# A change to a kernel

A Trainium2 kernel in Tile. Each change is traced through the code before it is run; then its result is given, and at the end why.

## The inputs

From the reference program:

~~~python
D_MODEL = 1024
BATCH = 1
SEQ = 512
DEPTH = 1
HEAD_DIM = 64
MEM_LEN = 256
GRID_W = 64
NA_HEADS = D_MODEL // (2 * HEAD_DIM)
NA_WIN_ROWS = 8
NA_WIN_COLS = 16
DIL_PAIRS = ((128, 1), (512, 4), (2048, 16))
DIL_GROUPS = len(DIL_PAIRS)
DIL_HEADS_PER_GROUP = D_MODEL // (4 * HEAD_DIM)
DIL_HEADS = DIL_GROUPS * DIL_HEADS_PER_GROUP
DIL_BLOCK = 128
MEM_HEADS = 4
T5_BUCKETS = 32
T5_MAX_DIST = 1024
N_GROUPS = 4
EXPERTS_PER_GROUP = 8
N_EXPERTS = N_GROUPS * EXPERTS_PER_GROUP
TOP_K = 2
D_EXPERT = D_MODEL // 2
MOE_BLOCK = 256
EPS = 1e-6
NEG_INF = -1e30
NA_W = NA_HEADS * HEAD_DIM
DIL_W = DIL_HEADS * HEAD_DIM
DIL_OUT_W = DIL_HEADS_PER_GROUP * HEAD_DIM
MEM_W = MEM_HEADS * HEAD_DIM
IN_COLS = 3 * NA_W + 3 * DIL_W + MEM_W
MIX_W = NA_W + DIL_OUT_W + MEM_W
IN_SPLITS = (NA_W, 2 * NA_W, 3 * NA_W, 3 * NA_W + DIL_W, 3 * NA_W + 2 * DIL_W, 3 * NA_W + 3 * DIL_W)
kernel_name = 'hybrid_natten_dilated_memory_hmoe_encoder'
_drawn_inputs = setup_inputs
def setup_inputs(seed: int = 0) -> dict:
    key = jax.random.key(seed)
    ks = jax.random.split(key, 18)
    f32 = jnp.float32
    def nrm(k, shape, sc):
        return jax.random.normal(k, shape, f32) * sc
    L = DEPTH
    return {
        'x': nrm(ks[0], (BATCH, SEQ, D_MODEL), 1.0),
        'mem': nrm(ks[1], (BATCH, MEM_LEN, D_MODEL), 1.0),
        'g_mix': 1.0 + nrm(ks[2], (L, D_MODEL), 0.02),
        'w_in': nrm(ks[3], (L, D_MODEL, IN_COLS), D_MODEL ** -0.5),
        'qk_gain': 1.0 + nrm(ks[4], (L, 3, 2, HEAD_DIM), 0.02),
        'na_rpb': nrm(ks[5], (L, NA_HEADS, 2 * NA_WIN_ROWS - 1, 2 * NA_WIN_COLS - 1), 0.1),
        't5_table': nrm(ks[6], (T5_BUCKETS, DIL_HEADS), 0.1),
        'g_mem': 1.0 + nrm(ks[7], (L, D_MODEL), 0.02),
        'w_mem_kv': nrm(ks[8], (L, D_MODEL, 2 * MEM_W), D_MODEL ** -0.5),
        'w_out': nrm(ks[9], (L, MIX_W, D_MODEL), MIX_W ** -0.5),
        'g_ffn': 1.0 + nrm(ks[10], (L, D_MODEL), 0.02),
        'w_r1': nrm(ks[11], (L, D_MODEL, N_GROUPS), D_MODEL ** -0.5),
        'b_r1': nrm(ks[12], (L, N_GROUPS), 0.01),
        'w_r2': nrm(ks[13], (L, D_MODEL, N_EXPERTS), D_MODEL ** -0.5),
        'b_r2': nrm(ks[14], (L, N_EXPERTS), 0.01),
        'w1': nrm(ks[15], (L, N_EXPERTS, D_MODEL, D_EXPERT), D_MODEL ** -0.5),
        'w3': nrm(ks[16], (L, N_EXPERTS, D_MODEL, D_EXPERT), D_MODEL ** -0.5),
        'w2': nrm(ks[17], (L, N_EXPERTS, D_EXPERT, D_MODEL), D_EXPERT ** -0.5),
    }
def setup_inputs(seed=0):
    import zlib
    import numpy as np
    out = dict(_drawn_inputs(seed))
    spreads = {}
    factors = {'g_mix': 3.76,
     'qk_gain': 4.464,
     'na_rpb': 2.933,
     't5_table': 3.163,
     'g_mem': 8.0,
     'b_r1': 23.648,
     'b_r2': 31.448,
     'g_ffn': 8.0}
    for name, (base, spread) in spreads.items():
        noise = np.random.default_rng([zlib.crc32(name.encode()), seed]).standard_normal(out[name].shape)
        drawn = base * np.exp(spread * noise) if base else spread * noise
        out[name] = jnp.asarray(drawn.astype(out[name].dtype))
    for name, factor in factors.items():
        out[name] = (out[name] * factor).astype(out[name].dtype)
    return out
~~~

## The kernel

This version passes the check below. Parts that the changes do not touch are left out, as marked.

~~~python
import math
from contextlib import ExitStack
import numpy as np
import concourse.bass as bass
import concourse.tile as tile
from concourse import mybir
from concourse.act_sets import SETS
from concourse.masks import make_identity
from concourse._compat import with_exitstack
F32 = mybir.dt.float32
F32R = mybir.dt.float32r
BF16 = mybir.dt.bfloat16
# ... lines 13 to 22 left out
KT = D // P
# ... lines 24 to 37 left out
def tile_encoder(ctx: ExitStack, tc, x, mem, g_mix, g_mem, g_ffk, w_in, w_kv, w_out, gains,
                 na_tab, dil_tab, w_r, b_r, w1, w3, w2, out):
    nc = tc.nc
    V = nc.vector
# ... lines 42 to 80 left out
    pts, lgs = [0], set()
# ... lines 82 to 124 left out
    def rstd_ops(st):
        return [
            ("V", 0.07, lambda: V.tensor_scalar(st[:, 1], st[:, 0], 1.0 / D, EPS, op0=ALU.mult, op1=ALU.add)),
            ("A", 0.1, lambda: nc.scalar.activation(st[:, 2], st[:, 1], AF.Ln)),
            ("A", 0.1, lambda: nc.scalar.activation(st[:, 2], st[:, 2], AF.Exp, scale=-0.5)),
            ("V", 0.07, lambda: V.tensor_mul(st[:, 3], st[:, 2], st[:, 2])),
            ("V", 0.07, lambda: V.tensor_mul(st[:, 3], st[:, 3], st[:, 1])),
            ("V", 0.07, lambda: V.tensor_scalar(st[:, 3], st[:, 3], -0.5, 1.5, op0=ALU.mult, op1=ALU.add)),
            ("V", 0.07, lambda: V.tensor_mul(st[:, 3], st[:, 3], st[:, 2])),
        ]
    def rstd_end(st):
        for _, _, op in rstd_ops(st):
# ... lines 137 to 140 left out
    for tag in [f"mix{a}{c}" for a in range(3) for c in "hl"] + [f"w{i}" for i in range(4, 2 * NW)] + ["mix3h", "mix3l"]:
# ... lines 142 to 155 left out
    class Group:
# ... lines 157 to 163 left out
        def load(self, parts=1):
            self.raw = granule("g", "wc").rearrange("p a (b c) -> p (a b) c", c=2 * P)
            src = self.src[:, self.col:self.col + 2 * P].rearrange("(k p) c -> p k c", p=P)
            for i in range(0, KT, KT // parts):
                ks = slice(i, i + KT // parts)
                nc.sync.dma_start(self.raw[:, ks], src[:, ks])
# ... lines 170 to 219 left out
    def qk_post(g, a, p, gi, order, rot, fac, dst):
# ... lines 221 to 228 left out
        V.tensor_reduce(w[:, 0], sq.rearrange("p (h d) -> p h d", d=64), axis=AX.X, op=ALU.add)
        while not rows_ready:
            yield
        V.tensor_scalar(w[:, 0], w[:, 0], rr(a), EPS, op0=ALU.mult, op1=ALU.add)
# ... lines 233 to 240 left out
        V.tensor_scalar(w[:, 2], w[:, 2], -0.5, 1.5, op0=ALU.mult, op1=ALU.add)
# ... lines 242 to 275 left out
        yield
        yield
        yield 1
        yield from pt_wait()
        q = pt("vtp")
        for i in range(4):
            nc.tensor.transpose(q[:, i * P:(i + 1) * P], vt[:, i * P:(i + 1) * P], ident)
        yield
        V.tensor_tensor(dst, q.rearrange("p (i c) -> p i c", c=P),
                        fac.unsqueeze(2).to_broadcast([P, 4, P]), op=ALU.mult)
        g.left -= 2
    def logits(qT, kT, q0, ks):
        lg = [bank(f"lg{j}", 1, f"lg{j}") for j in range(2)]
        for k0, n, c0 in ks:
            for j in range(2):
                nc.tensor.matmul(lg[j][:, c0:c0 + n], qT[j * 64:(j + 1) * 64, q0:q0 + P],
                                 kT[j * 64:(j + 1) * 64, k0:k0 + n], start=True, stop=True)
        return lg
    def softmax(lg, bias, lo, hi, pr, st, fill=True):
        if lo and fill:
            nc.gpsimd.memset(pr[:, :, 0:lo], 0.0)
        for j in range(2):
            if bias is not None:
                V.tensor_tensor_reduce(pr[:, j, lo:hi], lg[j][:, lo:hi], bias(j)[:, 0:hi - lo], 1.0, NEG,
                                       ALU.add, ALU.max, st[:, j, 0:1])
            else:
                V.tensor_reduce(st[:, j, 0:1], lg[j][:, lo:hi], axis=AX.X, op=ALU.max)
        V.tensor_scalar_mul(st[:, :, 1], st[:, :, 0], -1.0)
        for j in range(2):
            src = pr[:, j, lo:hi] if bias is not None else lg[j][:, lo:hi]
            nc.scalar.activation(pr[:, j, lo:hi], src, AF.Exp, bias=st[:, j, 1:2], accum_out=st[:, j, 2:3])
    def chunks(hi):
        return [(c, min(P, hi - c)) for c in range(0, hi, P)]
    def transpose_p(pr, cs):
        q = pt("pT")
        for j in range(2):
            for n, (c, w) in enumerate(cs):
                o = (j * len(cs) + n) * P
                nc.tensor.transpose(q[:w, o:o + P], pr[:, j, c:c + w], ident)
        return q
    def evict_p(q, cs):
        m = len(cs)
        sv = r2.tile([P, 4, P], F32, name="pTs", tag="pT", bufs=2)[:, 0:2 * m].rearrange("p (j c) q -> p j c q", c=m)
        qv = q[:, 0:2 * m * P].rearrange("p (j c q) -> p j c q", j=2, c=m)
        if all(w == P for c, w in cs):
            V.tensor_copy(sv, qv)
        else:
            for n, (c, w) in enumerate(cs):
                V.tensor_copy(sv[:w, :, n], qv[:w, :, n])
        return sv
    def pv(acc, sv, v, cs):
        for n, (c, w) in enumerate(cs):
            for j in range(2):
                nc.tensor.matmul(acc[j * 64:(j + 1) * 64, :], v(n, j)[:w, :], sv[:w, j, n, :],
                                 start=(n == 0), stop=(n == len(cs) - 1), skip_group_check=True)
    turn = [0]
    accs = {}
    live = [0]
    def acc_of(g):
        if g not in accs:
            accs[g] = bank("pv", 1, "acc")
        return accs[g]
    def ptile(name):
        live[0] += 1
        return r2.tile([P, 2, 256], F32, name=name, tag="pr", bufs=NPR)
    NPR = 4
    mixh, mixl, mixb = [None] * 8, [None] * 8, {}
    done_last = []
    def mix_tiles(k):
        t = granule("m", "mixm", F32R)
        for i in range(2):
            mixh[k // 2 * 2 + i], mixl[k // 2 * 2 + i] = t[:, 2 * i], t[:, 2 * i + 1]
    def mix_store(k, src, a=None):
        if k < 4:
            if a not in mixb:
                mixb[a] = [r1.tile([P, 4, P], F32R, name="mixb", tag=f"mix{a}{c}") for c in "hl"]
            h, l = [t[:, k] for t in mixb[a]]
        else:
            if mixh[k] is None:
                mix_tiles(k)
# ... lines 356 to 361 stand in the diff
        yield -2
        pr = ptile("pr")
        st = r2.tile([P, 2, 4], F32, name="st", tag="st", bufs=6)
        softmax(lg, bias, lo, hi, pr, st)
        if then:
            then()
        yield
        yield 0
        V.reciprocal(st[:, :, 3], st[:, :, 2])
        for j in range(2):
            V.tensor_scalar_mul(pr[:, j, lo:hi], pr[:, j, lo:hi], st[:, j, 3:4])
        yield
        while not (vready() and turn[0] == g and pts[0] < NPT):
            yield
            yield
        q = transpose_p(pr, chunks(hi))
        live[0] -= 1
        yield 0
        sv = evict_p(q, chunks(hi))
        yield 3
        acc = acc_of(g)
        place = slice(place * P, (place + 1) * P)
        pv(acc[:, place], sv, v, chunks(hi))
        yield
        after(acc, place)
        if last:
            turn[0] += 1
    dt = granule("b", "dt")
    qTd, kTd = {}, {}
    dil = {}
    def dil_unit(hp, g, i, left):
        yield from lg_wait(0, 1)
        if g == 0:
            lo, hi = (64, 256) if i == 0 else (0, 192) if i == 3 else (0, 256)
            ks = [(384, 128, 0), (0, 64, 128)] if i == 3 else [(128 * i + lo, hi - lo, lo)]
            lg = logits(qTd[0][:, hp], kTd[0][:, hp], i * P, ks)
            yield -2
            if hp == 0:
                if i == 0:
                    dil["p"] = granule("m", "dp0")
                pr = dil["p"][:, i].rearrange("p (j c) -> p j c", j=2)
            else:
                if i % 2 == 0:
                    dil["p", i // 2] = r3.tile([P, 2, 2, 256], F32, name="dp0", tag=("qTm", "kvm")[i // 2])
                pr = dil["p", i // 2][:, i % 2]
            dil[hp, 0, i] = (pr, lo, hi)
            softmax(lg, lambda j: dt[:, 2 * hp + j, lo:hi], lo, hi, pr, dil[hp, "st"][:, i, 0], False)
        else:
            lg = [bank(f"lg{j}", 1, f"lg{j}") for j in range(2)]
            for w in range(2):
                for j in range(2):
                    hs = slice(j * 64, (j + 1) * 64)
                    nc.tensor.matmul(lg[j][:, w * P:(w + 1) * P], qTd[w + 1][hs, hp, i * P:(i + 1) * P],
                                     kTd[w + 1][hs, hp, i * P:(i + 1) * P], start=True, stop=True)
            yield -2
            pr = r1.tile([P, 2, 2, P], F32, name="dp1", tag=f"mix{2 * hp + i // 2}{'hl'[i % 2]}")
            dil[hp, 1, i] = pr
            st = dil[hp, "st"][:, i, 1:3]
            for w in range(2):
                for j in range(2):
                    V.tensor_tensor_reduce(pr[:, w, j], lg[j][:, w * P:(w + 1) * P], dt[:, 2 * hp + j, 256 + w * P:384 + w * P],
                                           1.0, NEG, ALU.add, ALU.max, st[:, w, j, 0:1])
            V.tensor_scalar_mul(st[:, :, :, 1], st[:, :, :, 0], -1.0)
            for w in range(2):
                for j in range(2):
                    nc.scalar.activation(pr[:, w, j], pr[:, w, j], AF.Exp, bias=st[:, w, j, 1:2], accum_out=st[:, w, j, 2:3])
        left[0] -= 1
    def dil_merge(hp, box):
        stt = dil[hp, "st"]
        yield
        cl = r2.tile([P, 4, 2, 2, 2], F32, name="cl", tag="nat", bufs=2)
        nat = r2.tile([P, 4, 2, 2, 2], F32, name="nat", tag="nat", bufs=2)
        for w in range(2):
            V.tensor_copy(cl[:, :, :, :, w], stt[:, :, 1:3, :, 2 * w])
        yield
        yield from pt_wait()
        q = pt("sT1")
        for j in range(4):
            nc.tensor.transpose(q[0:8, j * P:(j + 1) * P], cl[:, j].rearrange("p g h w -> p (g h w)"), ident)
        yield
        row = box_v["row"][0:8, :, 0:P]
        V.tensor_copy(row.rearrange("p i (s j) -> p i s j", j=4), q[0:8, :].rearrange("p (j i s) -> p i s j", j=4, i=4))
        yield
        yield from pt_wait()
        q = pt("sT2")
        for i in range(4):
            nc.tensor.transpose(q[:, i * 8:(i + 1) * 8], row[:, i], ident[0:8, 0:8])
        yield
        V.tensor_copy(nat.rearrange("p i g h w -> p (i g h w)"), q[:, 0:32])
        mg = [stt[:, :, 0, :, 0], nat[:, :, 0, :, 0], nat[:, :, 1, :, 0]]
        dg = [stt[:, :, 0, :, 2], nat[:, :, 0, :, 1], nat[:, :, 1, :, 1]]
        w = r2.tile([P, 6, 4, 2], F32, name="mrg", tag="mrg", bufs=2)
        V.tensor_max(w[:, 0], mg[0], mg[1])
        V.tensor_max(w[:, 0], w[:, 0], mg[2])
        for g in range(3):
            V.tensor_sub(w[:, 1 + g], mg[g], w[:, 0])
        nc.scalar.activation(w[:, 1:4], w[:, 1:4], AF.Exp)
        yield
        yield
        V.tensor_mul(w[:, 0], w[:, 1], dg[0])
        for g in (1, 2):
            V.tensor_mul(w[:, 4], w[:, 1 + g], dg[g])
            V.tensor_add(w[:, 0], w[:, 0], w[:, 4])
        V.reciprocal(w[:, 0], w[:, 0])
        for g in range(3):
            V.tensor_mul(w[:, 1 + g], w[:, 1 + g], w[:, 0])
# ... lines 468 to 474 stand in the diff
            nc.tensor.transpose(q[0:4, i * P:(i + 1) * P], al[:, i], ident)
        yield
        row2 = box_v["row"][0:4, :, 0:P]
        V.tensor_copy(row2, q[0:4, :].rearrange("p (s j) -> p j s", j=4))
        yield
        yield from pt_wait()
        q = pt("sT4")
        for j in range(4):
            nc.tensor.transpose(q[:, j * 4:(j + 1) * 4], row2[:, j], ident[0:4, 0:4])
        yield
        acl = r2.tile([P, 4, 2, 2], F32, name="acl", tag="acl", bufs=2)
        V.tensor_copy(acl.rearrange("p j g h -> p (j g h)"), q[:, 0:16])
        box.append((w, acl))
    def dil_pv(hp, g, i, box, turn_of, vready):
        yield 0
        w, acl = box[0]
        h0 = 2 * hp
        if g == 0:
            pr, lo, hi = dil[hp, 0, i]
            for j in range(2):
                V.tensor_scalar_mul(pr[:, j, lo:hi], pr[:, j, lo:hi], w[:, 1, i, j:j + 1])
        else:
            pr = dil[hp, 1, i]
            V.tensor_mul(pr, pr, acl[:, i].unsqueeze(3).to_broadcast([P, 2, 2, P]))
        yield
        while not (vready() and turn[0] == turn_of and pts[0] < NPT):
            yield
            yield
        if g == 0:
            cs = [(64, 64), (P, P)] if i == 0 else chunks(hi)
            q = transpose_p(pr, cs)
        else:
            q = pt("pT")
            for n in range(4):
                nc.tensor.transpose(q[:, n * P:(n + 1) * P], pr[:, n // 2, n % 2], ident)
        yield 0
        sv = evict_p(q, cs if g == 0 else chunks(256))
        yield 3
        acc = acc_of(turn_of)
        if g == 0:
            def v(c, j):
                h = h0 + j
                return box_v["e"][:, hp, j * 64:(j + 1) * 64] if i + c == 4 else box_v["d"][:, i + c, h * 64:(h + 1) * 64]
            pv(acc[:, i * P:(i + 1) * P], sv, v, cs)
        else:
            for w in range(2):
                for j in range(2):
                    o = 256 * (w + 1) + (h0 + j) * 64
                    nc.tensor.matmul(acc[j * 64:(j + 1) * 64, i * P:(i + 1) * P], box_v["d"][:, i, o:o + 64], sv[:, w, j],
                                     start=(w == 0), stop=(w == 1), skip_group_check=True)
        yield
        if i == 3 and g == 1:
            tmp = r3.tile([P, 512], F32, name="dtmp", tag="dtmp", bufs=1)
            nc.scalar.activation(by_tok(tmp).rearrange("p s j -> p j s"), acc.rearrange("p (j s) -> p j s", j=4), AF.Copy)
            dil[hp, "tmp"] = tmp
            turn[0] += 1
        if i == 3 and g == 0:
            tmp = dil[hp, "tmp"]
            V.tensor_add(tmp, tmp, acc)
            turn[0] += 1
            yield
            yield
            mix_store(4 + hp, by_row(tmp))
    def qk_tile(name, dt=F32):
        return big.tile([P, 2, S], dt, name=name, tag="qk", bufs=6)
    hTg = {c: [granule("h", f"hT{c}{j}", F32R) for j in range(2)] for c in "hl"}
    hT = {c: [g[:, k, :] for g in hTg[c] for k in range(4)] for c in "hl"}
    mT2 = {c: [r1.tile([P, 2, M], F32R, name=f"mT{c}{q}", tag=f"mix{q}{c}") for q in range(4)] for c in "hl"}
    mT = {c: [mT2[c][k // 2][:, k % 2, :] for k in range(KT)] for c in "hl"}
    fac = cst.tile([P, 5, 2, 4], F32, name="fac")
    box_v = {}
    def facs(kind):
        return [lambda a, i=i: fac[:, kind, i, a:a + 1] for i in range(2)]
    def qk(base, gi, order, rot, dd, key):
        def post(g, a, p):
            if key not in dd:
                dd[key] = qk_tile("qk")
                if base == QA:
                    na_prefetch(0)
                    na_prefetch(1)
# ... lines 555 to 581 left out
                box_v["a"] = big.tile([P, 4, 512], F32, name="va", tag="va")
            return v_turn(g, b, p, "col", fac[:, 3, 0], box_v["a"][:, :, (2 * n + b) * P:(2 * n + b + 1) * P])
        return Group(w_in, VA + 256 * n, post, dims=True)
    qTd, kTd, qTa, kTa = {}, {}, {}, {}
    gq = [qk(QD, 2, "cls" if w else "nat", False, qTd, w) for w in range(3)]
    gk = [qk(KD, 3, "cls" if w else "nat", w == 0, kTd, w) for w in range(3)]
    km, vm = Group(w_kv, 0, mem_k, steps=2, rows=mT), Group(w_kv, M, mem_v, steps=2, rows=mT)
    qm = Group(w_in, QM, mem_q)
    gv = [dil_v(w) for w in range(3)]
    aq = [qk(QA, 0, "col", False, qTa, n) for n in range(2)]
    ak = [qk(KA, 1, "col", True, kTa, n) for n in range(2)]
    av = [na_v(n) for n in range(2)]
    groups = [gq[0], gk[0], km, vm, qm, gq[1], gk[1], gq[2], gk[2], gv[0], gv[1], gv[2],
              aq[0], ak[0], av[0], aq[1], ak[1], av[1]]
    def room():
        return live[0] < NPR
    left = {0: [8], 1: [8]}
    boxes = {0: [], 1: []}
    TM, T12, T0, TA = (0, 1), (2, 4), (3, 5), (6, 7, 8, 8)
    def dil_logits(hp, g):
        for i in range(4):
            soft_q.append((lambda: gk[2 * g].done and (g == 1 or hp == 0 or turn[0] > TM[1]), dil_unit(hp, g, i, left[hp])))
    def mem_unit(hp, a):
        yield from unit(TM[hp], a, a, mm["q"][:, hp], mm["kv"][:, 0, hp], [(0, M, 0)], None, 0, M,
                        lambda c, j: mm["kv"][:, 1, c, (2 * hp + j) * 64:(2 * hp + j + 1) * 64], lambda: vm.done,
                        lambda acc, place: mix_store(6 + hp, acc) if a == 3 else None, a == 3)
    for hp in range(2):
        dil[hp, "st"] = r2.tile([P, 4, 3, 2, 4], F32, name="dst", tag="dst", bufs=2)
    dil_logits(0, 0)
    for hp in range(2):
        for a in range(4):
            soft_q.append((lambda: qm.done and km.done and room(), mem_unit(hp, a)))
    dil_logits(1, 0)
    for hp in range(2):
        dil_logits(hp, 1)
        out_q.append((lambda hp=hp: left[hp][0] == 0, dil_merge(hp, boxes[hp])))
        for g in (1, 0):
            for i in range(4):
                out_q.append((lambda hp=hp: bool(boxes[hp]),
                              dil_pv(hp, g, i, boxes[hp], (T12 if g else T0)[hp], lambda: all(g.done for g in gv))))
    nab = {}
    na_order = [(hp, a) for hp in range(2) for a in range(4)] + [(hp, a) for a in range(4) for hp in (2, 3)]
    def na_prefetch(n):
        if n < len(na_order) and n not in nab:
            hp, a = na_order[n]
            lo, hi = NA_KEYS[a]
            if not nab:
                box_v["b"] = rk.tile([P, 2, 2, 256], F32, name="nab", tag="G")
            nab[n] = box_v["b"][:, n % 2]
            nc.scalar.dma_start(nab[n][:, :, 0:hi - lo],
                                na_tab[2 * hp:2 * hp + 2, :, NA_COL[a]:NA_COL[a] + hi - lo].rearrange("h p c -> p h c"))
    def na_unit(n, hp, a):
        lo, hi = NA_KEYS[a]
        ks = [(384, 128, 0), (0, 64, 128)] if a == 3 else [(128 * a + lo, hi - lo, lo)]
        def after(acc, place):
            mix_store(hp, acc[:, place], a)
            if hp == 3:
                done_last.append(a)
        yield from unit(TA[hp], a if hp < 2 else a % 2 * 2 + hp - 2, a, qTa[hp // 2][:, hp % 2], kTa[hp // 2][:, hp % 2], ks,
                        lambda j: nab[n][:, j], lo, hi,
                        lambda c, j: box_v["a"][:, (a + c) % 4, (2 * hp + j) * 64:(2 * hp + j + 1) * 64], lambda: av[hp // 2].done,
                        after, a == 3 and hp != 2, lambda: na_prefetch(n + 2))
    for n, (hp, a) in enumerate(na_order):
        soft_q.append((lambda hp=hp: ak[hp // 2].done and room(), na_unit(n, hp, a)))
    st = r2.tile([P, 4, 4], F32, name="rst", tag="rst", bufs=2)
    def rows_turn(a):
        q = [bank(f"lg{j}", 1, "rT") if a % 2 else pt("rT") for j in range(2)]
        for k in range(KT):
            nc.tensor.transpose(q[k // 4][:, k % 4 * P:(k % 4 + 1) * P], x_sb[:, a, k * P:(k + 1) * P], ident)
        return q
    def rows_split(a, q, *others):
        others = list(others) + [lambda: None] * 4
        ts = []
        for j in range(2):
            t = r2.tile([P, 2, 256], F32, name="rt", tag="pr", bufs=NPR).rearrange("p a (b c) -> p (a b) c", c=P)
            V.tensor_tensor(t, q[j].rearrange("p (b c) -> p b c", c=P), gx[:, 4 * j:4 * j + 4].unsqueeze(2).to_broadcast([P, 4, P]),
                            op=ALU.mult)
            ts.append(t)
        hl = [[hTg[p][j][:, :, a * P:(a + 1) * P] for p in "hl"] for j in range(2)]
        for j in range(2):
# ... lines 662 to 668 stand in the diff
        if a >= 2:
            V.tensor_tensor_reduce(junk, x_sb[:, a], x_sb[:, a], 1.0, 0.0, ALU.mult, ALU.add, st[:, 0, a:a + 1])
        else:
            nc.scalar.activation(junk, x_sb[:, a], AF.Square, accum_out=st[:, 0, a:a + 1])
    rdr = drp.tile([S], F32, name="rdr")
    def fac_now():
        V.tensor_copy(fac[:, 0, 0], rstd_end(st))
        factor(0)
        rows_ready.append(True)
    def rows_late():
        yield
        q = rows_turn(2)
        yield
        rows_squares(2)
        rows_squares(3)
        rows_split(2, q)
        yield
        yield from lg_wait(0, 1)
        q = rows_turn(3)
        yield -1
        rows_split(3, q)
        fac_now()
        yield
        yield
        nc.scalar.dma_start(rdr.rearrange("(a p) -> p a", p=P), fac[:, 0, 0])
        for _ in range(4):
            yield
        nc.sync.dma_start(fac[:, 1, 0], rdr.rearrange("(s j) -> s j", j=4))
        nc.sync.dma_start(fac[:, 2, 0, 1:4], rdr[64:448].rearrange("(b p) -> p b", p=P))
        nc.sync.dma_start(fac[0:64, 2, 0, 0:1], rdr[448:512].rearrange("(p o) -> p o", o=1))
        for n, i, c, w in ((0, 0, 56, 8), (64, 0, 0, 8), (0, 1, 8, 16), (0, 2, 24, 16), (0, 3, 40, 16)):
            nc.sync.dma_start(fac[n:n + 8 * w, 3, 0, i:i + 1],
                                bass.AP(tensor=rdr.tensor, offset=rdr.offset + c, ap=[[1, w], [64, 8], [1, 1]]))
    def factor(n):
        V.scalar_tensor_tensor(fac[:, n, 1], fac[:, n, 0], 1.0 / 64, fac[:, n, 0], op0=ALU.mult, op1=ALU.mult)
    mem_sb = granule("m", "mem_sb")
    ms = [[mem_sb[:, 2 * a + f] for f in range(2)] for a in range(2)]
    def mem_rows():
        for _ in range(3):
            yield
            yield
        yield
        sm = r2.tile([P, 4, 4], F32, name="rst", tag="rst", bufs=2)
        for a in range(2):
            for f in range(2):
                junk = r2.tile([P, 512], BF16, name="junk", tag="pT", bufs=2)
                nc.scalar.activation(junk, ms[a][f], AF.Square, accum_out=sm[:, 0, 2 * f + a:2 * f + a + 1])
        for k in range(0, KT, 2):
            yield
            yield from pt_wait()
            q = pt("mTp")
            for j in range(2):
                for a in range(2):
                    nc.tensor.transpose(q[:, (2 * j + a) * P:(2 * j + a + 1) * P],
                                        ms[a][(k + j) // 4][:, (k + j) % 4 * P:((k + j) % 4 + 1) * P], ident)
            yield
            for j in range(2):
                s = q[:, j * M:(j + 1) * M]
                nc.scalar.activation(mT["h"][k + j], s, AF.Copy, scale=gm[:, k + j:k + j + 1])
                V.scalar_tensor_tensor(mT["l"][k + j], s, gm[:, k + j:k + j + 1], mT["h"][k + j], op0=ALU.mult, op1=ALU.subtract)
            if k == 2:
                V.tensor_add(sm[:, 0, 0:2], sm[:, 0, 0:2], sm[:, 0, 2:4])
                V.tensor_copy(fac[:, 4, 0, 0:2], rstd_end(sm[:, :, 0:2]))
                V.scalar_tensor_tensor(fac[:, 4, 1, 0:2], fac[:, 4, 0, 0:2], 1.0 / 64, fac[:, 4, 0, 0:2], op0=ALU.mult, op1=ALU.mult)
    def consts_late():
        yield
        nc.scalar.dma_start(wr, w_r.rearrange("(k p) c -> p k c", p=P))
        nc.scalar.dma_start(br, bass.AP(tensor=b_r.tensor, offset=b_r.offset, ap=[[0, P], [1, 36]]))
        nc.scalar.dma_start(gfk, g_ffk)
        yield
        yield
        yield
        yield
        V.tensor_tensor(wr, wr, gfk[:, 1].unsqueeze(2).to_broadcast([P, KT, 36]), op=ALU.mult)
    def load_x(*rows, n=1):
        for a in rows:
            for c in range(0, D, D // n):
                nc.sync.dma_start(x_sb[:, a, c:c + D // n], x[a * P:(a + 1) * P, c:c + D // n])
    q = pt("warm")
    for k in range(14):
# ... lines 749 to 786 left out
    def load_w(count=1):
        for _ in range(count):
# ... lines 789 to 795 left out
            if kind in BUFS:
                t = granule(kind, f"w{w}_{e}_{q}")
            else:
                t = rings[kind].tile([P, 4, 512], F32, name=f"w{w}_{e}_{q}", tag="ring" + kind, bufs=RING.count(kind))
# ... lines 800 to 901 left out
    def run_tasks():
# ... lines 903 to 910 left out
        while left:
            best = None
            for t in left:
                if all(d in end for d in t.deps):
# ... lines 915 to 918 left out
            _, t, at = best
# ... lines 920 to 929 left out
    def route():
# ... lines 931 to 938 left out
        def rows(a):
# ... lines 940 to 964 left out
            w = [task("V", 0.07, lambda: V.tensor_add(s[:, 0], sqs[:, a, 0:1], sqs[:, a, 1:2]), sq_done.get((a, 0)), sq_done.get((a, 1)))]
# ... lines 966 to 968 left out
            lgt = task("V", 0.17, lambda: V.scalar_tensor_tensor(lg[:, a], st["l"][:, 0:36], r, br, op0=ALU.mult, op1=ALU.add), rl, r_done)
            def high():
                if a < 3:
                    th[a], tl[a] = [qk_tile("th", F32R).rearrange("p a b -> p (a b)") for _ in range(2)]
# ... lines 973 to 989 left out
        def choose(a, lgt):
# ... lines 991 to 1010 left out
            t = v(0.11, lambda: V.tensor_tensor(fm().rearrange("p (g e) -> p g e", g=4), FL.rearrange("p (g e) -> p g e", g=4),
                                                bias().unsqueeze(2).to_broadcast([P, 4, 8]), op=ALU.add), t)
# ... lines 1013 to 1030 left out
                        Gs.append(G_tile())
                    V.tensor_scalar(Gs[0][:, a, j], places_, at[:, a, j:j + 1], None, op0=ALU.is_equal)
                G_last.append(v(0.2, slots, t))
            ge_ = v(0.07, lambda: V.tensor_scalar(ge(), G4, m(0), None, op0=ALU.subtract), t0)
            ge_ = task("A", 0.2, lambda: nc.scalar.activation(ge(), ge(), AF.Exp, accum_out=m(8)), ge_)
            e_ = v(0.07, lambda: V.tensor_sub(m(6), best()[:, 1:2], best()[:, 0:1]), best_)
            e_ = task("A", 0.1, lambda: nc.scalar.activation(m(6), m(6), AF.Exp), e_)
            g0 = v(0.1, lambda: V.tensor_scalar(g[:, 0:1], m(6), 1.0, m(8), op0=ALU.add, op1=ALU.mult), e_, ge_)
            g0 = v(0.07, lambda: V.reciprocal(g[:, 0:1], g[:, 0:1]), g0)
            g1 = v(0.07, lambda: V.tensor_mul(g[:, 1:2], g[:, 0:1], m(6)), g0)
            E, eng, slow = (V, "V", 1) if a in ON_DVE else (nc.gpsimd, "G", 2)
            def e(dur, fn, *deps):
                return task(eng, dur * slow, fn, *deps)
            c_ = e(0.1, lambda: E.tensor_add(C(), o[:, :, 0:16], o[:, :, 16:32]), o0, o1)
            def v0():
                t = (r3, r2)[a // 2].tile([P, S], F32R, name="val", tag=("vt", "pT")[a // 2], bufs=2)
                st["A"], st["v"] = t[:, 0:256].rearrange("p (k s) -> p k s", k=2), t[:, 256:352].rearrange("p (k v e) -> p k v e", k=2, v=3)
                E.tensor_scalar(st["v"][:, :, 0], C(), pos1[:, a:a + 1], None, op0=ALU.mult)
            v_ = e(0.17, v0, c_)
            vg = e(0.1, lambda: E.tensor_mul(Cg(), C(), g.unsqueeze(2).to_broadcast([P, 2, 16])), c_, g1)
            v1 = e(0.08, lambda: E.tensor_copy(st["v"][:, :, 1], Cg()), vg, v_)
            v2 = e(0.1, lambda: E.tensor_sub(st["v"][:, :, 2], Cg(), st["v"][:, :, 1]), v1)
            rc = task("A", 0.2, lambda: nc.scalar.activation(rank[:, a], st["q"], AF.Copy), rk_)
            t = [v(0.11, lambda k=k: V.tensor_tensor_reduce((d, fm)[k](), o[:, k], st["q"], 1.0, 0.0, ALU.mult, ALU.add, ps_()[:, k:k + 1]), rk_, t)
                 for k in range(2)]
            free_lg[a] = t[1]
            A_ = [e(0.24, lambda k=k: E.tensor_scalar(st["A"][:, k], places_, ps_()[:, k:k + 1], None, op0=ALU.is_equal), t[k], v_) for k in range(2)]
            def first_gather(i):
                if a == 0:
                    first_x.append(bank("pj", 2, "xq"))
                for k in (2 * i, 2 * i + 1):
                    for n, t in enumerate((th[a], tl[a])):
                        nc.tensor.matmul(first_x[i][:, (k % 2) * 256:(k % 2) * 256 + 256], t[:, k * P:(k + 1) * P], Gs[0][:, a],
                                         start=(a == 0 and k % 2 == 0 and n == 0), stop=(a == 3 and n == 1), skip_group_check=True)
            gt_ = None
            for i in range(2):
                gt_ = task("P", 0.43, lambda i=i: first_gather(i), *G_last[-2:], f_done[a, 0], x_got.get((a - 1, i)), last_p[0], gt_)
                x_got[a, i] = gt_
            def table():
                if a == 0:
                    tb[0] = bank("pv", 1, "tb")
                for k in range(2):
                    nc.tensor.matmul(tb[0][:, 0:48], st["A"][:, k], st["v"][:, k].rearrange("p v e -> p (v e)"),
                                     start=(a == 0 and k == 0), stop=(a == 3 and k == 1))
            tb_done[a] = task("P", 0.1, table, A_[1], A_[0], v2, tb_done.get(a - 1))
        for a, n in LISTED:
            block[0] = a
            def mm(a=a, n=n):
                wo_products(a, n, (0, 1, 2, 3))
                parts[a, n] = pos[n]
            p = task("P", 2.57, mm, *wop_prev[-2:-1], *last_p)
            last_p[:] = [p]
            x_done[a, n] = task("V", 0.6, lambda a=a, n=n: add_x(a, n, parts[a, n]), p)
            wop_prev.append(x_done[a, n])
            sq_done[a, n] = task("A", 0.62, lambda a=a, n=n: square(a, n), x_done[a, n])
        G_last = []
        for a in range(4):
            block[0] = a
            rows(a)
        task("P", 3.0, lambda: None, x_got[3, 1])
        run_tasks()
    ON_DVE = (3,)
    tab = small("tab", [P, 32])
    slot = small("slot", [P, 4, 16])
    gate = small("gate", [P, 16])
    tb = [None]
    def wo_post(a, n, p, last):
        yield 6
        sl = x1[:, a, n * 512:(n + 1) * 512]
        V.tensor_add(sl, sl, p)
        if last:
            junk = r3.tile([P, 512], BF16, name="junk", tag="dtmp", bufs=1)
            nc.scalar.activation(junk, sl, AF.Square, accum_out=sqs[:, a, n:n + 1])
    pos = {}
    def wo_products(a, n, ks):
        p = pos[n] = bank("pj", 2, "wop")
        for k in ks:
            h, l = wo_parts[n, k]
            mh, ml = [t[:, k] for t in mixb[a]] if k < 4 else (mixh[k][:, a * P:(a + 1) * P], mixl[k][:, a * P:(a + 1) * P])
            nc.tensor.matmul(p, mh, h, start=(k == ks[0]), stop=False)
# ... lines 1111 to 1117 stand in the diff
                wo_products(a, n, (4, 5, 6, 7))
                join(wo_post(a, n, pos[n], False))
            def before():
                for w, k in (((1, 4 + a),), ((0, a), (1, a)))[n]:
                    wo_split(w, k)
                if a == 3 and n == 0:
                    load_wo(1, 0)
                if a == 0 and n == 1:
                    load_w()
                if a == 3 and n == 1:
                    load_w(4)
            until(ready((4, 5, 6, 7)))
            step(products, before)
    for a, n in FIRST:
        def products():
            wo_products(a, n, (0, 1, 2, 3))
            join(wo_post(a, n, pos[n], True))
        until(lambda: a in done_last)
        step(products)
    until(lambda: not active)
    assert not soft_q and not out_q
    route()
    load_w(2)
    keep.close()
    moe = ExitStack()
    ring_ = moe.enter_context(tc.tile_pool(name="ringd", bufs=1, reuse_waits="tile"))
    for kind in "dejk":
        rings[kind] = ring_
        ring_.tile([P, 4, 512], F32, name="place", tag="ring" + kind)
    load_w(4)
    att_stack.close()
    wk_ = moe.enter_context(tc.tile_pool(name="wk", bufs=1, side="right", reuse_waits="tile"))
    rings["v"] = rings["w"] = wk_
    for tag, n, bufs in (("xT", 2, 6), ("u", 2, 1), ("uT", 2, 1), ("ringw", 8, 1), ("ringv", 8, 1)):
        for _ in range(bufs):
            wk_.tile([P, n * 256], F32, name="place", tag=tag, bufs=bufs)
    def scale_x(q, k0):
        xT = wk_.tile([P, 2, 2 * P], F32, name="xT", tag="xT", bufs=6)
        V.tensor_tensor(xT, q, gfk[:, 0, k0:k0 + 2].unsqueeze(2).to_broadcast([P, 2, 2 * P]), op=ALU.mult)
        return xT
    xT = [scale_x(q.rearrange("p (k s) -> p k s", k=2), 2 * i) for i, q in enumerate(first_x)]
    for a in range(4):
        V.tensor_scalar(slot[:, a], tb[0][:, 0:16], float(a * P), None, op0=ALU.subtract)
    V.tensor_copy(tab, tb[0][:, 16:48])
    V.tensor_add(gate, tab[:, 0:16], tab[:, 16:32])
    ps_stack.close()
    ps2 = moe.enter_context(tc.tile_pool(name="ps2", bufs=1, space=PS, reuse_waits="tile"))
    def trp(name):
        return ps2.tile([P, 4, P], F32, name=name, tag="tr", bufs=3)
    def one_hot(pr):
        ot = wk_.tile([P, 4, P], F32R, name="ot", tag="ot", bufs=2)
        V.tensor_tensor(ot, iota.unsqueeze(1).to_broadcast([P, 4, P]), slot[:, :, pr:pr + 1].to_broadcast([P, 4, P]), op=ALU.is_equal)
        return ot
    def spread(pr):
        G = G_tile()
        V.tensor_tensor(G, places_.unsqueeze(1).unsqueeze(1).to_broadcast([P, 4, 2, P]),
                        at[:, :, pr:pr + 2].unsqueeze(3).to_broadcast([P, 4, 2, P]), op=ALU.is_equal)
        return G
    def gather(G, k0):
        q = trp("xTp")
        for k in (k0, k0 + 1):
            for n, (t, a) in enumerate((t, a) for a in range(4) for t in (th, tl)):
                nc.tensor.matmul(q[:, 2 * (k - k0):2 * (k - k0) + 2, :], t[a][:, k * P:(k + 1) * P], G[:, a],
                                 start=(n == 0), stop=(n == 7))
        return scale_x(q.rearrange("p (k j) s -> p k (j s)", j=2), k0)
    def up_tile(w):
        return ps2.tile([P, F], F32, name=f"h{w}", tag="hy", bufs=2)
    def up_half(pr, w, q, p, between=()):
        for k in range(4 * q, 4 * q + 4):
            for h in range(2):
                o = pr % 2 * P + h * 64
                nc.tensor.matmul(p[h * 64:(h + 1) * 64, :], xT[k // 2][:, k % 2, o:o + 64], wt[pr, w, q, h][:, k % 4, :],
                                 start=(k == 0), stop=(k == KT - 1), skip_group_check=True)
            if k % 4 == 3:
                load_w(2)
            if k % 4 == 1 and between:
                between.pop(0)()
    def up(pr, w, between=()):
        p, between = up_tile(w), list(between)
        for q in range(2):
# ... lines 1198 to 1210 left out
    def leftover():
# ... lines 1212 to 1219 left out
        V.tensor_reduce(ovp, rank.rearrange("p a e -> p (a e)"), axis=AX.X, op=ALU.add)
# ... lines 1221 to 1267 left out
    def expert_out(pr, uT):
        ot = one_hot(pr)
        ys = [ps2.tile([P, 512], F32, name="y", tag="hy", bufs=2) for _ in range(2)]
        for q in range(2):
            for n, y in enumerate(ys):
# ... lines 1273 to 1277 left out
                if q:
                    yh, yl = [wk_.tile([P, 512], F32R, name="y" + c, tag="y" + c, bufs=2) for c in "hl"]
# ... lines 1280 to 1283 left out
    def last_out(pr, uT):
# ... lines 1285 to 1294 left out
        def gated(c0, n):
            yh, yl = [wk_.tile([P, 512], F32R, name="y" + c, tag="xT", bufs=6)[:, 0:n] for c in "hl"]
# ... lines 1297 to 1341 left out
    with tc.If(flag > 0):
        with tc.tile_pool(name="ov", bufs=1) as ov, tc.tile_pool(name="ovps", bufs=1, space=PS) as ovs:
            with tc.For_i(0, NE) as e:
# ... lines 1345 to 1350 left out
                for a in range(4):
# ... lines 1352 to 1376 left out
                    for n in range(2):
# ... lines 1378 to 1380 left out
                        V.scalar_tensor_tensor(o[:, n * 512:(n + 1) * 512], y, gv, o[:, n * 512:(n + 1) * 512],
                                               op0=ALU.mult, op1=ALU.add)
# ... lines 1383 to 1441 left out
~~~

## The check

Each version is built for the chip and then run in the instruction-level simulator with its race detector on. The run must end, and the outputs must be finite and agree with the reference within bounds. A version can fail by a data race, a semaphore race, a deadlock, NaN or inf, wrong values, a read of memory that it has not written, or a refusal by the build. The simulator fills memory that was never written with NaN and refuses most reads of bytes that still belong to an earlier tile. Tile gives a tile its slot at its first write; tiles of one tag take their slots in the order in which the code first writes them, while other ready work may be reordered; a deadlock over slots is found when the kernel is built. The race detector takes semaphore waits and drains, with what follows from them, as order. Queue order serves between TensorE's matmuls and transposes, except in the row-tile case below; on another engine it does not order a compute instruction's write after an earlier compute instruction's read, whatever the distance. It also counts as data races, when nothing orders them, two engines on one PSUM bank and 32-partition quadrant, reads included; two matmuls from different row tiles of one tiling mode into one bank and quadrant; and two Pool instructions in which different Q7 cores both read or both write the same 16 partitions, the cores being counted from each operand's start partition. A wait on an engine's compute instruction covers its earlier compute instructions. Most reads of SBUF or PSUM bytes last written under another tensor's name are refused, padding included.

## Change 1, to the kernel above

~~~diff
--- before.py
+++ after.py
@@ -356,6 +356,8 @@
             h, l = (mixh[k], mixl[k]) if len(src.shape) == 2 else (by_col(mixh[k]), by_col(mixl[k]))
         nc.scalar.activation(h, src, AF.Copy)
         V.tensor_sub(l, src, h)
+        stored.add(k)
+    stored = set()
     def unit(g, place, a, qT, kT, ks, bias, lo, hi, v, vready, after, last, then=None):
         yield from lg_wait(0, 1)
         lg = logits(qT, kT, a * P, ks)
@@ -468,7 +470,8 @@
         al = r2.tile([P, 4, 4], F32, name="al", tag="al", bufs=1)
         for g in range(2):
             V.tensor_copy(al[:, :, 2 * g:2 * g + 2], w[:, 2 + g])
-        yield
+        for _ in range(4):
+            yield
         yield from pt_wait()
         q = pt("sT3")
         for i in range(4):
@@ -662,7 +665,7 @@
             nc.scalar.activation(hl[j][0], ts[j], AF.Copy)
             others[j]()
         for j in range(2):
-            (nc.gpsimd if a else V).tensor_sub(hl[j][1], ts[j], hl[j][0])
+            V.tensor_sub(hl[j][1], ts[j], hl[j][0])
             others[2 + j]()
     def rows_squares(a):
         junk = r2.tile([P, D], BF16, name="junk", tag="pT", bufs=2)
@@ -1111,7 +1114,7 @@
             nc.tensor.matmul(p, mh, l, start=False, stop=False)
             nc.tensor.matmul(p, ml, h, start=False, stop=(k == ks[-1]))
     def ready(ks):
-        return lambda: all(mixh[k] for k in ks)
+        return lambda: all(k in stored for k in ks)
     for n in range(2):
         for a in range(4):
             def products():
~~~

### Trace

1. Hunks, in order.
- `mix_store` gains `stored.add(k)`, and `stored = set()` follows it. No buffer is touched.
- `dil_merge` has four yields instead of one between writing `al` (r2, tag "al", bufs=1) and `pt("sT3")`.
- `rows_split` puts the subtraction into `hl[j][1]` on VectorE for every `a`. It touches `rt` (tag "pr") and the `hTg` granules.
- `ready` tests `k in stored` instead of `mixh[k]`. It gates reads of the "mixm" granules.

2. Is `stored` bound when used? `mix_store` is only defined at that point; its calls lie in generators that are created and advanced further down. `stored = set()` runs at function level right after the def. The name resolves as a closure variable before any call.

3. Can the new `ready` stay false for ever? It needs 4, 5, 6 and 7. Value 4+hp comes from `mix_store(4 + hp, by_row(tmp))` at i == 3, g == 0, so 4 and 5. Value 6+hp comes from `mix_store(6 + hp, acc) if a == 3`, so 6 and 7. The function has no return before `stored.add(k)`, and both branches (k<4, k>=4) reach it. All four arrive if the queues drain, which the later `assert not soft_q and not out_q` demands in any case.

4. Does the gate make anything circular? A store of 5 needs turn 5 = `T0[1]`. Turns run 0, 1 (mem), 2, 3 (hp 0), 4, 5 (hp 1). Each increments at its last unit. These wait on `gv`, `vm`, `boxes` and `pts`, and none of those printed conditions names a wo product. The body of `until` is left out, but the later `until(lambda: a in done_last)` asks for turn 6 and beyond through the same mechanism. No cycle appears.

5. What did the old gate allow? `mix_tiles(4)` sets both `mixh[4]` and `mixh[5]`, so it turned true once 4 was stored. The new one is true only after h and l of 5 are emitted. `wo_products` reads `mixh[5]` and `mixl[5]` with k=5, so under the new gate their writers precede the reads in the code. The added yields delay that writer too, and the gate covers the delay.

6. The yields: can another generator destroy state in the gap? Live across it are `w` (tag "mrg", bufs 2) and `al` (bufs 1). `al` is asked for twice in all, once per hp. A second `al` written before hp 0's transposes were traced would need merge 1 running beside merge 0. In `out_q`, merge 1 stands behind eight `dil_pv` of hp 0, each gated on `bool(boxes[0])`, which is filled only by `box.append((w, acl))` at merge 0's end. If the queue is served from its head, as its order suggests, the merges do not overlap. The serving lines are left out.

7. `box_v["row"]` is shared. In the gap it holds nothing needed: sT2 has already been traced and copied to `nat`, and `row2` is written afresh at `[0:4, :, 0:P]` after sT3. The writes of `row2` and its readback are separated by the same yields as earlier. Its PSUM slot is requested after `pt_wait()`, after the new yields, so no slot is held longer.

8. Do later turns starve "pr"? `ptile` raises `live` and `transpose_p` is followed by a decrement. NA units at turn 6 may hold up to four slots while the dilated units finish. The dilated units use "dp0", the "qTm"/"kvm" tags and the "mix" tags, not "pr". `mixb[a]` reuses `mix{a}{h,l}` from `dp1`, but its store follows turn 6, after every `dp1` transpose at turns 2 and 4. The delay cannot invert this.

9. VectorE subtraction: `ts[j]` is F32 in SBUF and `hl[j][0]` and `hl[j][1]` are F32R in SBUF, all on 128 partitions from 0. The `a == 0` call already used these shapes on V. Both inputs start in one quadrant, so the hang condition on two SBUF inputs in the Trainium skill's VectorE page does not arise. The `rt` tile is written by V, read by ScalarE Copy, then by V; h comes from ScalarE. Tile emits the semaphore for h, and releases `rt` only after both readers. The value is the same fp32 difference.

10. Slot cycles: V now carries subs for rows 1 to 3. Each sub needs only a ScalarE copy, which needs only a V multiply traced before it. With two `rt` per call and four slots, two calls fit, and a third waits on subs that are earlier in V order. It closes.

11. Weighing: the riskiest access is the read of `mixh[5]`/`mixl[5]` in `wo_products` after a delayed merge. `all(k in stored for k in ks)` closes it. The remaining doubt is changed interleaving in unprinted driver lines. The forecast is a pass.

Verdict before the run: it passes the check (chance of passing: 86 in 100).

### Result

The version passed the check.

## Why change 1 passed

A near version read memory that it had not written, or went out of bounds:

~~~text
RuntimeError: Attempt to read data for sbuf tensor mixm_3228 (id: 341) accessed memory that's potentially conflicting with
  - dp0_923 (line 68, id: 119)
~~~

From that version to this one:

~~~diff
--- before.py
+++ after.py
@@ -357,4 +357,6 @@
         nc.scalar.activation(h, src, AF.Copy)
         V.tensor_sub(l, src, h)
+        stored.add(k)
+    stored = set()
     def unit(g, place, a, qT, kT, ks, bias, lo, hi, v, vready, after, last, then=None):
         yield from lg_wait(0, 1)
@@ -1113,5 +1115,5 @@
             nc.tensor.matmul(p, ml, h, start=False, stop=(k == ks[-1]))
     def ready(ks):
-        return lambda: all(mixh[k] for k in ks)
+        return lambda: all(k in stored for k in ks)
     for n in range(2):
         for a in range(4):
~~~

The fragile place is the read of `mixh[5]` and `mixl[5]` in `wo_products(a, n, (4, 5, 6, 7))`. `mix_tiles` takes one "mixm" granule and sets the list entries of both members of a pair, so the `mix_store` of 4 makes `mixh[5]` true while its quarter-tiles are unwritten. The old `ready` tested only `mixh[k]`. The added yields in `dil_merge` delay the stores of both 4 and 5, since each hp merges once, and can leave the driver issuing products between those two stores.

The near version has those yields and the VectorE subtraction but keeps the old test. Its run refused a read of `mixm_3228` whose bytes conflict with `dp0_923`. The softmax tile `granule("m", "dp0")` comes from the same granule kind, so the read met an earlier tile's bytes. That the part read was 5 is likely; the message names only the tile.

`stored.add(k)` comes after both `nc.scalar.activation(h, src, AF.Copy)` and `V.tensor_sub(l, src, h)`, and `all(k in stored for k in ks)` waits for all four. The writers of h and l then stand before the matmuls in traced order, and Tile derives the dependency.

The kernel before the change had the same weak test; only its interleaving, with one yield there, put the store of 5 first. The deciding rule, that the simulator refuses most reads of bytes that still belong to an earlier tile, comes from the stated check and the message.

On a chip. No chip run of this version is shown, and a pass in the simulator leaves that open.

The trace in hindsight. The forecast was right. Step 5 decided it: `mix_tiles(4)` sets `mixh[4]` and `mixh[5]` together, the old gate opened at the store of 4, and the new gate needs the store of 5. Step 3 rightly showed that all of 4 to 7 get stored. 

Steps 4 and 6 rested on left-out driver lines: the body of `until` and the serving of `out_q`. The pass settles both for this build: the stricter gate did not stall, and the two merges did no harm to `al`. It also settles step 10's question about the "pr" slots. The near version's run shows that the gate is needed with these yields, which step 5 implied but did not state.

To carry over. When a change delays one producer of a tile that several producers fill, check whether the consumer's readiness test records the writes themselves or only that the shared tile was created.
